# A change to a kernel

A Trainium2 kernel in Tile. Each change is traced through the code before it is run; then its result is given, and at the end why.

## The inputs

From the reference program:

~~~python
D_MODEL = 1024
BATCH = 1
SEQ = 128
DEPTH = 1
DEC_BATCH = 1
DEC_SEQ = 512
PAST_LEN = 128
GRID_W = 64
N_HEADS = 8
HEAD_K = 128
HEAD_V = 128
QK_DIM = N_HEADS * HEAD_K
V_DIM = N_HEADS * HEAD_V
QKV_DIM = 2 * QK_DIM + V_DIM
CHUNK = 64
SHORT_CONV = 5
CONV_DIM = 512
CONV_WIDTH = 31
FF_DIM = ((8 * D_MODEL // 3 + 255) // 256) * 256
IN_DIM = QKV_DIM + V_DIM + 4 * N_HEADS + 2 * CONV_DIM + 2 * D_MODEL
SPLITS = (QKV_DIM, QKV_DIM + V_DIM, QKV_DIM + V_DIM + 4 * N_HEADS,
          QKV_DIM + V_DIM + 4 * N_HEADS + 2 * CONV_DIM)
EPS = 1e-6
kernel_name = "hybrid_deltanet_conformer_diffusion_step"
_first_inputs = setup_inputs
_narrow_inputs = setup_inputs
~~~

The reference program's inputs, by name, type and shape:

~~~text
x_prompt: float32 [1, 128, 1024]
x_sample: float32 [1, 512, 1024]
state_delta: float32 [1, 1, 2, 8, 128, 128]
c: float32 [1, 1024]
c_ctx: float32 [1024]
w_ada: float32 [1, 1024, 6144]
b_ada: float32 [1, 6144]
norm1: float32 [1, 1024]
w_in: float32 [1, 1024, 7200]
conv_qkv: float32 [1, 5, 3072]
a_log: float32 [1, 2, 8]
dt_bias: float32 [1, 2, 8]
norm_o: float32 [1, 128]
w_a_out: float32 [1, 1024, 1024]
conv_dw: float32 [1, 31, 512]
b_dw: float32 [1, 512]
ln_g: float32 [1, 512]
ln_b: float32 [1, 512]
w_b_out: float32 [1, 512, 1024]
w_o: float32 [1, 1024, 1024]
norm2: float32 [1, 1024]
w_gu: float32 [1, 1024, 5632]
w_down: float32 [1, 2816, 1024]
norm_f: float32 [1024]
~~~

## The kernel

This version passes the check below. Parts that the changes do not touch are left out, as marked.

~~~python
import math
from contextlib import ExitStack
from itertools import chain
import concourse.bass as bass
from concourse import mybir
from concourse.masks import make_identity
from concourse._compat import with_exitstack
F32 = mybir.dt.float32
F32R = mybir.dt.float32r
F16 = mybir.dt.float16
I32 = mybir.dt.int32
AF = mybir.ActivationFunctionType
ALU = mybir.AluOpType
PSUM = bass.MemoryType.PSUM
DRAM = bass.MemoryType.DRAM
P = 128
D = 1024
NK = D // P
H = 8
NCH = 5
COLS = 644
HALF = 322
OFF = [0, 130, 258, 386, 514]
SPANS = [(0, 128), (130, 512)]
FF = 2816
NF = FF // P
CW = 31
EPS = 1e-6
NEG = -1.0e30
C_Z, C_AB, C_GLU, C_GATE = 3072, 4096, 4128, 5152
GRP = ((0, 4), (4, 1))
CONV_RATE = 5
PRI_A, PRI_B = 800, 400
def chain_late(make):
    yield from make()
@with_exitstack
def hybrid_step(ctx, tc, I, O, dbg=None):
    nc = tc.nc
    es = ctx.enter_context
    V, S_, G, PE = nc.vector, nc.scalar, nc.gpsimd, nc.tensor
    sb = es(tc.tile_pool(name="sb", bufs=1))
    dr = es(tc.tile_pool(name="dr", bufs=1, space=DRAM))
    ps = es(tc.tile_pool(name="ps", bufs=4, space=PSUM))
    BUFS = {"wr": 2, "wl": 2, "wh": 2, "sub": 3, "H": 4, "K": 4, "Q": 3, "C": 4, "F": 2, "dd": 4, "v2": 3, "S": 2, "y32": 2}
    SIZE = {"wr": 1024, "wl": 1024, "wh": 1024, "sub": 1024, "H": 4 * COLS, "K": 4 * COLS,
            "Q": 4 * COLS, "C": 2 + COLS, "F": COLS, "dd": 256, "v2": 512, "S": 512, "y32": 512}
    def T_(tag, name, dt=F32, cols=None):
        return sb.tile([P, cols or SIZE[tag]], dt, tag=tag, name=name, bufs=BUFS[tag])
    def const(name, shape, dt=F32):
        return sb.tile(list(shape), dt, name=name, bufs=1)
    def mm_ps():
        return ps.tile([P, 512], F32, tag="mm", name="mm")
    def sm_ps(dt=F32):
        return ps.tile([P, 512], dt, tag="sm", name="sm")
    def g3(ap, a):
        return ap.rearrange("p (a b) -> p a b", a=a)
    def bc(ap, shape):
        return ap.to_broadcast(shape)
    def dump(name, ap):
        if dbg is not None and name in dbg:
            nc.sync.dma_start(out=dbg[name], in_=ap.bitcast(F32) if ap.dtype == F32R else ap)
    def split(hi, lo, x, lo_eng=None):
        S_.activation(hi, x, AF.Copy)
        (lo_eng or V).tensor_tensor(out=lo, in0=x, in1=hi.bitcast(F32), op=ALU.subtract)
    def order(ins, before):
        tc.add_manual_dep(ins.ins, before.ins.name,
                          mybir.DependencyInfo(mybir.DependencyClass.NoSync, mybir.DependencyReason.DATA),
                          reason="order")
    def load_w(src, lo_eng=None, after=None):
        a, b = src.shape[1], src.shape[2]
        n = a * b
        wr = T_("wr", "wr")
        ld = nc.sync.dma_start(out=g3(wr[:, :n], a), in_=src)
        if after is not None:
            order(ld, after)
        wh = T_("wh", "wh", F32R)
        wl = T_("wl", "wl", F32R)
        split(wh[:, :n], wl[:, :n], wr[:, :n], lo_eng or G)
        return g3(wh[:, :n], a), g3(wl[:, :n], a)
    def cols_of(w, c0, n=P):
        return w[:, c0:c0 + n].rearrange("(k p) c -> p k c", p=P)
    def proj(w, xh, xl, nk):
        pp = (mm_ps(), mm_ps())
        wh, wl = w
        for kt in range(nk):
            for j, (a, b) in enumerate(((wh, xh), (wh, xl), (wl, xh))):
                for hf in range(2):
                    PE.matmul(pp[hf][:, :HALF], a[:, kt, :],
                              b[kt // 4][:, kt % 4, hf * HALF:(hf + 1) * HALF],
                              start=(kt == 0 and j == 0), stop=(kt == nk - 1 and j == 2))
        return pp
    def halves(pp, ap):
        for hf in range(2):
            yield pp[hf][:, :HALF], ap[:, hf * HALF:(hf + 1) * HALF]
    def rms_scale(out, ss, n):
        V.tensor_scalar(out=out, in0=ss, scalar1=1.0 / n, scalar2=EPS, op0=ALU.mult, op1=ALU.add)
        G.tensor_tensor(out=out, in0=out, in1=bc(mhalf, list(out.shape)), op=ALU.pow)
    x_rows = [I["x_prompt"][0]] + [I["x_sample"][0, 128 * i:128 * i + 128] for i in range(4)]
    w_in, w_ada = I["w_in"][0], I["w_ada"][0]
    wao, wbo, wo, wgu, wd = (I[k][0] for k in ("w_a_out", "w_b_out", "w_o", "w_gu", "w_down"))
    def load_x(n):
        t = T_("Q", f"x{n}")
        x3 = g3(t[:, :2560], NCH)
        c = slice(512 * n, 512 * n + 512)
        nc.sync.dma_start(out=x3[:, 0, :], in_=I["x_prompt"][0][:, c])
        nc.sync.dma_start(out=x3[:, 1:, :], in_=I["x_sample"][0][:, c].rearrange("(i p) c -> p i c", p=P))
        return x3
    rows = T_("dd", "rows")[:, :P]
    G.memset(rows, 0.0)
    for k, (nm, n) in enumerate((("c_ctx", 8), ("c", 8), ("norm1", 8), ("norm2", 8))):
        src = I[nm] if nm == "c_ctx" else I[nm][0]
        nc.sync.dma_start(out=rows[8 * k:8 * k + 8, :], in_=src.rearrange("(a b) -> a b", b=P))
    xs = [load_x(0), load_x(1)]
# ... lines 114 to 129 left out
    gdr = dr.tile([2, 2, D], F32, name="gdr")
    gcd = dr.tile([2, H, NCH, P], F32, name="gcd")
    ogd = dr.tile([H, P, COLS], F32, name="ogd")
    zd = dr.tile([H, P, COLS], F32, name="zd")
    tgd = dr.tile([2 * NK, P, COLS], F32, name="tgd")
    ucd = dr.tile([4, P, COLS], F32, name="ucd")
    atd = dr.tile([2, 2, NCH, P, 2, P], F32, name="atd")
# ... lines 137 to 159 left out
    for n in range(2):
        for i in range(NCH):
# ... lines 162 to 167 left out
            if i % 2 == 0:
                S_.activation(dst, g3(pt, 4), AF.Copy)
            else:
                V.tensor_copy(dst, g3(pt, 4))
    for pr in range(4):
        ws = []
        for j in range(2):
            w = T_("K" if j == 0 else "Q", f"wada{pr}{j}")[:, :2048].rearrange("p (k c) -> p k c", k=NK)
            nc.sync.dma_start(out=w, in_=cols_of(w_ada, 1024 * j + 256 * pr, 256))
            ws.append(w)
# ... lines 178 to 233 left out
    NY = NCH * 32
# ... lines 235 to 241 left out
    def exact_exp(out, x, tmp):
        n = x.shape[1]
        k, r, u = (tmp[:, j * n:(j + 1) * n] for j in range(3))
        ki = tmp[:, 3 * n:4 * n].bitcast(I32)
        V.tensor_scalar(out=r, in0=x, scalar1=-87.0, scalar2=87.0, op0=ALU.max, op1=ALU.min)
        V.tensor_scalar(out=k, in0=r, scalar1=1.4426950408889634, scalar2=12582912.0, op0=ALU.mult, op1=ALU.add)
        V.tensor_scalar(out=k, in0=k, scalar1=12582912.0, scalar2=None, op0=ALU.subtract)
# ... lines 249 to 255 left out
    for c0, cn in GRP:
# ... lines 257 to 261 left out
        V.tensor_scalar(out=y[:, c0:c0 + cn, 1, :], in0=pt[:, :cn, 32:48], scalar1=-1.0, scalar2=None, op0=ALU.mult)
    V.scalar_tensor_tensor(out=ex[:, :NY], in0=yf, scalar=-1.0, in1=yf, op0=ALU.mult, op1=ALU.min)
    etmp = T_("sub", "etmp")
    exact_exp(ex, ex, etmp)
# ... lines 266 to 271 left out
    NT = 8
# ... lines 273 to 279 left out
    NG = 2 * H * NCH
    def v4(ap):
        return ap.rearrange("p (d h c) -> p d h c", d=2, h=H)
# ... lines 283 to 293 left out
    for d in range(2):
        sg = 1 if d == 0 else -1
        a, b = (0, -1) if d == 0 else (0, -1)
        G.affine_select(out=tri[:, 0, d, :], in_=tri[:, 0, d, :], pattern=[[sg, P]], compare_op=ALU.is_ge,
                        fill=0.0, base=0, channel_multiplier=-sg)
        G.affine_select(out=tri[:, 1, d, :], in_=tri[:, 1, d, :], pattern=[[-sg, P]], compare_op=ALU.is_gt,
                        fill=0.0, base=0, channel_multiplier=sg)
        G.affine_select(out=tri[:, 2, d, :], in_=tri[:, 2, d, :], pattern=[[0, P]], compare_op=ALU.is_ge,
                        fill=0.0, base=(63 if d == 0 else -64), channel_multiplier=-sg)
        G.affine_select(out=maskadd[:, d, :], in_=maskadd[:, d, :], pattern=[[sg, P]], compare_op=ALU.is_ge,
                        fill=NEG, base=0, channel_multiplier=-sg)
        o4 = off16[:, d, :].rearrange("p (b r) -> p b r", b=4)
        G.affine_select(out=o4, in_=o4, pattern=[[32 * sg, 4], [0, 32]], compare_op=ALU.is_gt, fill=0.0,
                        base=(0 if d == 0 else -31), channel_multiplier=-sg)
    V.tensor_tensor(out=tri[:, 2], in0=tri[:, 0], in1=tri[:, 2], op=ALU.subtract)
    dec = const("dec", [P, 3, NG])
# ... lines 310 to 312 left out
    for d in range(2):
        r = slice(40 * d, 40 * d + 40)
        for k in range(3):
            PE.matmul(pg[:, 80 * k + 40 * d:80 * k + 40 * d + 40], tri[:, k, d, :], g[:, r], start=True, stop=True)
    ones = T_("dd", "ones")[:, :P]
    G.memset(ones, 1.0)
    PE.matmul(pg[:, 240:320], ones, g, start=True, stop=True)
    V.tensor_copy(gc, pg[:, 160:240])
    V.tensor_tensor(out=bcol, in0=lb, in1=gc, op=ALU.subtract)
# ... lines 322 to 336 left out
    NX = 3
    L16 = [const(f"L16{i}", [P, 4, P], F16) for i in range(6)]
    XA = [const(f"XA{i}", [P, 4, P], F16) for i in range(NX)]
    XB = [const(f"XB{i}", [P, 4, P], F16) for i in range(NX)]
    for t in XA + XB:
        G.memset(t, 0.0)
    def proj_in(col, after=None):
        return proj(load_w(cols_of(w_in, col), after=after), hh, hl, NK)
    def conv_silu(pp, ct, out):
# ... lines 346 to 356 left out
        S_.activation(ci[:, :n], acc[:, :n], AF.Tanh, scale=0.5)
        out = acc if out is None else out
        V.scalar_tensor_tensor(out=out[:, :n], in0=ci[:, :n], scalar=1.0, in1=acc[:, :n], op0=ALU.add, op1=ALU.mult)
        return out
    def t_chunks(src, fn):
        for c0, cn in GRP:
            pt = g3(sm_ps(), 4)
            for c in range(cn):
                PE.transpose(pt[:, c, :], src(c0 + c), ident)
            fn(c0, cn, pt[:, :cn, :])
    sj = const("sj", [P, P], F16)
    class Head:
        pass
    def head_qkv(h, T):
        kt_ = T_("K", "K")
        k3 = kt_.rearrange("p (a b) -> p a b", a=4)
        T.q2 = k3[:, 0, :]
        T.kT, T.ktok, T.vtok = (k3[:, j, :640].rearrange("p (c i) -> p c i", c=NCH) for j in (1, 2, 3))
        ssq = sb.tile([P, 2, NCH], F32, tag="ssq", name="ssq", bufs=4)
        T.rn = rn = sb.tile([P, 2, NCH], F32, tag="rn", name="rn", bufs=4)
        got = G.memset(k3[:, 3, 640:], 0.0)
        def take(j, keep):
            def fn(c0, cn, pt):
                for c in range(cn):
                    S_.activation(sj, pt[:, c, :], AF.Square, accum_out=ssq[:, j, c0 + c:c0 + c + 1])
                if keep is not None:
                    S_.activation(keep[:, c0:c0 + cn, :], pt, AF.Copy)
            return fn
        def norm(j):
            V.tensor_scalar(out=rn[:, j], in0=ssq[:, j], scalar1=4 * EPS, scalar2=None, op0=ALU.add)
            G.tensor_tensor(out=rn[:, j], in0=rn[:, j], in1=bc(mhalf, [P, NCH]), op=ALU.pow)
        k2 = conv_silu(proj_in(1024 + 128 * h, got), 8 + h, None)
        flush()
        yield 7.0
        pp = proj_in(128 * h, got)
        t_chunks(lambda c: k2[:, OFF[c]:OFF[c] + P], take(1, T.ktok))
        norm(1)
        V.tensor_tensor(out=T.ktok, in0=T.ktok, in1=bc(rn[:, 1, :].unsqueeze(2), [P, NCH, P]), op=ALU.mult)
        conv_silu(pp, h, T.q2)
        yield 9.0
        pp = proj_in(2048 + 128 * h, got)
        t_chunks(lambda c: T.q2[:, OFF[c]:OFF[c] + P], take(0, None))
        norm(0)
        t_chunks(lambda c: T.ktok[:, c, :],
                 lambda c0, cn, pt: S_.activation(T.kT[:, c0:c0 + cn, :], pt, AF.Copy))
        v2 = conv_silu(pp, 16 + h, None)
        late.append(lambda: t_chunks(
            lambda c: v2[:, OFF[c]:OFF[c] + P],
            lambda c0, cn, pt: S_.activation(T.vtok[:, c0:c0 + cn, :], pt, AF.Copy, scale=0.5)))
        yield 9.0
    late = []
    def flush():
        while late:
            late.pop(0)()
    def v5(t):
        return t[:, :2560].rearrange("p (d h c i) -> p d h c i", d=2, h=2, c=NCH)
    def pair_prep(p, TT, R):
# ... lines 414 to 416 left out
        for j_ in range(2):
            h = 2 * p + j_
            T = TT[j_]
# ... lines 420 to 427 left out
            for c0 in range(0, NCH, 2):
                pt = g3(sm_ps(), 4)
                cc = range(c0, min(c0 + 2, NCH))
                for c in cc:
                    j = 2 * (c - c0)
                    PE.matmul(pt[:, j, :], T.kT[:, c, :], T.kT[:, c, :], start=True, stop=True)
                    PE.matmul(pt[:, j + 1, :], T.kT[:, c, :], T.q2[:, OFF[c]:OFF[c] + P], start=True, stop=True)
                for c in cc:
                    j = 2 * (c - c0)
# ... lines 437 to 440 left out
            for d in range(2):
                v = Bn[:, d, j_]
                G.affine_select(out=v, in_=v, pattern=[[0, NCH], [1, P]], compare_op=ALU.not_equal, fill=-1.0,
                                base=0, channel_multiplier=-1)
            yield 12.0
        Cc = T_("sub", "Cc").rearrange("p (n c) -> p n c", n=32)
        G.memset(Cc[:, 20:, :], 0.0)
# ... lines 448 to 451 left out
        M = T_("sub", "M").rearrange("p (n c) -> p n c", n=32)
        V.transpose(out=M, in_=Cc.rearrange("p n c -> p c n"))
        Xf = T_("sub", "X")
        X = Xf.rearrange("p (n c) -> p n c", n=32)
        G.affine_select(out=X, in_=M, pattern=[[1, 32], [-1, 32]], compare_op=ALU.is_gt, fill=0.0, base=0,
                        channel_multiplier=0)
        tmp = sb.tile([P, 256], F32, tag="stmp", name="stmp", bufs=1)
# ... lines 459 to 465 left out
        T1 = T_("sub", "T1").rearrange("p (n c) -> p n c", n=32)
        T2 = T_("sub", "T2").rearrange("p (n c) -> p n c", n=32)
        V.transpose(out=T1, in_=X.rearrange("p r c -> p c r"))
        V.transpose(out=T2, in_=X)
        yield 25.0
        Bd = Bt[:, :2560].rearrange("p (d n i) -> p d n i", d=2, n=10)
        def invert(k, lane):
# ... lines 473 to 475 left out
            if k < 4:
# ... lines 477 to 480 left out
                def v(t):
                    return t
            else:
                parts = ((0, 2, 0, 8), (2, 2, 1, 8))
                B4, off = Bd[:, :, 8:10, :], off16.unsqueeze(2)
                shape = [P, 2, 2, P]
                def v(t):
                    return t.rearrange("p (a b) i -> p a b i", a=2)
            blocks = [B4[:, j, :] if k < 4 else B4[:, j // 2, j % 2, :] for j in range(4)]
            G.tensor_tensor(out=v(ct), in0=B4, in1=bc(off, shape), op=ALU.mult)
            for o, cnt, d, n0 in parts:
                n0 += 10 * d
                for b in range(4):
                    r = slice(32 * b, 32 * b + 32)
                    for dst, src in ((xa, T1 if d == 0 else T2), (xb, T2 if d == 0 else T1)):
                        S_.activation(dst[r, o:o + cnt, 32 * b:32 * b + 32],
                                      src[r, :, n0:n0 + cnt].rearrange("p o n -> p n o"), AF.Copy)
            yield
            def mm4(lhs, rhs):
                pt = g3(sm_ps(), 4)
                for j in range(4):
                    PE.matmul(pt[:, j, :], lhs[j], rhs[:, j, :], start=True, stop=True)
                return pt
            def l4(t):
                return [t[:, j, :] for j in range(4)]
            S_.activation(a, mm4(l4(ct), xa), AF.Copy)
            S_.activation(atr, mm4(l4(xa), ct), AF.Copy)
            yield
            V.tensor_tensor(out=zt, in0=mm4(l4(a), xb), in1=xb, op=ALU.add)
            S_.activation(a2, mm4(l4(atr), a), AF.Copy)
            yield
            V.tensor_tensor(out=yt, in0=mm4(l4(a2), zt), in1=zt, op=ALU.add)
            yield
            ptr = g3(sm_ps(F16), 4)
            for j in range(4):
                PE.transpose(ptr[:, j, :], yt[:, j, :], ident16)
            y32 = g3(T_("y32", "y32"), 4)
            S_.activation(y32, ptr, AF.Copy)
            yield
            V.tensor_tensor(out=rr, in0=mm4(blocks, y32), in1=bc(ident.unsqueeze(1), [P, 4, P]), op=ALU.add)
            yield
            V.tensor_tensor(out=B4, in0=v(mm4(l4(rr), yt)), in1=v(yt), op=ALU.add)
            yield
        lanes = [chain(*(invert(k, lane) for k in range(lane, 5, NX))) for lane in range(NX)]
        while lanes:
            for ln in list(lanes):
                if next(ln, 0) == 0:
                    lanes.remove(ln)
                else:
                    yield 1.5
        R.Y1 = Bn
    def pair_scan(p, TT, R):
        Y1 = R.Y1
        R.oacc = oacc = sb.tile([P, 2, NCH, P], F32, tag="oacc", name="oacc", bufs=1)
        S = None
        seen = set()
        DJ = [(d, j) for d in range(2) for j in range(2)]
        def q4(ap):
            return ap.rearrange("p (d j i) -> p d j i", d=2, j=2)
        for step in range(NCH):
            ck = (0, 0) if step == 0 else (step, NCH - step)
            first = step == 0
            at = q4(aux_at[step % 2])
            for d in range(2):
                nc.sync.dma_start(out=at[:, d], in_=atd[p % 2, d, ck[d]])
            if step == 1:
                S = q4(T_("S", "S"))
                for d in range(2):
                    nc.sync.dma_start(out=S[:, d], in_=I["state_delta"][0, 0, d, 2 * p:2 * p + 2]
                                      .rearrange("h k v -> k h v"))
            if not first:
                r = q4(T_("v2", "r"))
                pr = q4(sm_ps())
                for d, j in DJ:
                    PE.matmul(pr[:, d, j, :], TT[j].kT[:, ck[d], :], S[:, d, j, :], start=True, stop=True)
                for d, j in DJ:
                    c, h = ck[d], 2 * p + j
                    V.scalar_tensor_tensor(out=r[:, d, j, :], in0=pr[:, d, j, :], scalar=neg_eg[:, d, h, c:c + 1],
                                           in1=TT[j].vtok[:, c, :], op0=ALU.mult, op1=ALU.add)
                pq = q4(sm_ps())
                for d, j in DJ:
                    PE.matmul(pq[:, d, j, :], TT[j].q2[:, OFF[ck[d]]:OFF[ck[d]] + P], S[:, d, j, :],
                              start=True, stop=True)
                for d, j in DJ:
                    c, h = ck[d], 2 * p + j
                    if (j, c) not in seen:
                        seen.add((j, c))
                        S_.activation(oacc[:, j, c, :], pq[:, d, j, :], AF.Copy, scale=eg[:, d, h, c:c + 1])
                    else:
                        V.scalar_tensor_tensor(out=oacc[:, j, c, :], in0=pq[:, d, j, :], scalar=eg[:, d, h, c:c + 1],
                                               in1=oacc[:, j, c, :], op0=ALU.mult, op1=ALU.add)
            pv = q4(sm_ps())
            for d, j in DJ:
                rhs = TT[j].vtok[:, ck[d], :] if first else r[:, d, j, :]
                PE.matmul(pv[:, d, j, :], Y1[:, d, j, ck[d], :], rhs, start=True, stop=True)
            vn = q4(T_("v2", "vn"))
            S_.activation(vn, pv, AF.Copy)
            if step != NCH - 1:
                vw = q4(T_("v2", "vw"))
                for d in range(2):
                    V.tensor_tensor(out=vw[:, d], in0=pv[:, d],
                                    in1=bc(wk[:, d, 2 * p:2 * p + 2, ck[d]:ck[d] + 1], [P, 2, P]), op=ALU.mult)
                pS = q4(sm_ps())
                for d, j in DJ:
                    PE.matmul(pS[:, d, j, :], TT[j].ktok[:, ck[d], :], vw[:, d, j, :], start=True, stop=True)
                Sn = q4(T_("S", "Sn"))
                if first:
                    S_.activation(Sn, pS, AF.Copy)
                    for d in range(2):
                        nc.sync.dma_start(out=O["new_state_delta"][0, 0, d, 2 * p:2 * p + 2]
                                          .rearrange("h k v -> k h v"), in_=Sn[:, d])
                else:
                    for d, j in DJ:
                        V.scalar_tensor_tensor(out=Sn[:, d, j, :], in0=S[:, d, j, :],
                                               scalar=egl[:, d, 2 * p + j, ck[d]:ck[d] + 1], in1=pS[:, d, j, :],
                                               op0=ALU.mult, op1=ALU.add)
                    S = Sn
            po = q4(sm_ps())
            for d, j in DJ:
                PE.matmul(po[:, d, j, :], at[:, d, j, :], vn[:, d, j, :], start=True, stop=True)
            for d in range(2):
                o = oacc[:, :, ck[d], :]
                if first and d == 0:
                    S_.activation(o, po[:, d], AF.Copy)
                else:
                    V.tensor_tensor(out=o, in0=po[:, d], in1=o, op=ALU.add)
            yield 10.0
    def pair_out(p, TT, R):
        oacc = R.oacc
        so = sb.tile([P, 3, 2, NCH], F32, tag="so", name="so", bufs=2)
        sso, cq, fo = so[:, 0], so[:, 1], so[:, 2]
        for j in range(2):
            for c in range(NCH):
                S_.activation(sj, oacc[:, j, c, :], AF.Square, accum_out=sso[:, j, c:c + 1])
            V.tensor_scalar(out=cq[:, j, :], in0=TT[j].rn[:, 0, :], scalar1=128.0 ** -0.5, scalar2=None, op0=ALU.mult)
        V.tensor_tensor(out=fo, in0=cq, in1=cq, op=ALU.mult)
        V.tensor_tensor(out=fo, in0=fo, in1=sso, op=ALU.mult)
        V.tensor_scalar(out=fo, in0=fo, scalar1=1.0 / 128, scalar2=EPS, op0=ALU.mult, op1=ALU.add)
        G.tensor_tensor(out=fo, in0=fo, in1=bc(mhalf.unsqueeze(2), [P, 2, NCH]), op=ALU.pow)
        V.tensor_tensor(out=fo, in0=fo, in1=cq, op=ALU.mult)
        for j in range(2):
            V.tensor_tensor(out=oacc[:, j], in0=oacc[:, j], in1=bc(fo[:, j].unsqueeze(2), [P, NCH, P]), op=ALU.mult)
        yield 3.0
        for j in range(2):
            t = T_("C", "onT")
            G.memset(t[:, 128:130], 0.0)
            G.memset(t[:, 642:644], 0.0)
            pl = sm_ps()
            for c in range(1, NCH):
                PE.transpose(pl[:, 128 * c - 128:128 * c], oacc[:, j, c, :], ident)
            S_.activation(t[:, 130:642], pl, AF.Copy, scale=vC[:, 72:73])
            pl = sm_ps()
            PE.transpose(pl[:, :P], oacc[:, j, 0, :], ident)
            S_.activation(t[:, 0:128], pl[:, :P], AF.Copy, scale=vC[:, 72:73])
            nc.sync.dma_start(out=ogd[2 * p + j], in_=t[:, :COLS])
            yield 4.0
    def tap(k, t4):
        return vB[:, 4 * k + t4:4 * k + t4 + 1]
    def glu(t4):
        u = T_("F", "u")
        tu = T_("C", "tu")[:, :COLS]
        for s, d in halves(proj_in(C_GLU + 512 + 128 * t4), tu):
            S_.activation(d, s, AF.Tanh, scale=0.5)
        yield 7.0
        for hf, (s, d) in enumerate(halves(proj_in(C_GLU + 128 * t4), u)):
            V.scalar_tensor_tensor(out=d, in0=tu[:, hf * HALF:(hf + 1) * HALF], scalar=1.0, in1=s,
                                   op0=ALU.add, op1=ALU.mult)
        conv_q.append(glu_conv(t4, u))
        yield 7.0
    def glu_conv(t4, u):
        acc = T_("F", "uacc")
        V.tensor_scalar(out=acc, in0=u, scalar1=tap(15, t4), scalar2=vB[:, 124 + t4:125 + t4],
                        op0=ALU.mult, op1=ALU.add)
        ug = u[:, 130:642].rearrange("p (r w) -> p r w", w=64)
        ag = acc[:, 130:642].rearrange("p (r w) -> p r w", w=64)
        for k in range(CW):
            dl = k - 15
            if dl == 0:
                continue
            a0, a1 = max(0, -dl), max(0, dl)
            V.scalar_tensor_tensor(out=acc[:, a0:128 - a1], in0=u[:, a0 + dl:128 - a1 + dl], scalar=tap(k, t4),
                                   in1=acc[:, a0:128 - a1], op0=ALU.mult, op1=ALU.add)
            if t4 < 2:
                V.scalar_tensor_tensor(out=ag[:, :, a0:64 - a1], in0=ug[:, :, a0 + dl:64 - a1 + dl],
                                       scalar=tap(k, t4), in1=ag[:, :, a0:64 - a1], op0=ALU.mult, op1=ALU.add)
            elif abs(dl) < 8:
                lo, hi = 130 + 64 * a0, 642 - 64 * a1
                V.scalar_tensor_tensor(out=acc[:, lo:hi], in0=u[:, lo + 64 * dl:hi + 64 * dl], scalar=tap(k, t4),
                                       in1=acc[:, lo:hi], op0=ALU.mult, op1=ALU.add)
            yield
        nc.sync.dma_start(out=ucd[t4], in_=acc)
    conv_q = []
    def conv_some(n):
        while n > 0 and conv_q:
            if next(conv_q[0], 0) is None:
                n -= 1
            else:
                conv_q.pop(0)
    def gate_z(h):
        pz = proj_in(C_Z + 128 * h)
        t = T_("C", "tz")[:, :COLS]
        for s, d in halves(pz, t):
            S_.activation(d, s, AF.Tanh, scale=0.5)
        for s, d in halves(pz, t):
            V.scalar_tensor_tensor(out=d, in0=d, scalar=1.0, in1=s, op0=ALU.add, op1=ALU.mult)
        nc.sync.dma_start(out=zd[h], in_=t)
        yield 7.0
    def gate_m(m):
        t = T_("C", "tgt")[:, :COLS]
        for s, d in halves(proj_in(C_GATE + 128 * m), t):
            S_.activation(d, s, AF.Tanh, scale=0.5)
        nc.sync.dma_start(out=tgd[m], in_=t)
        yield 7.0
    def ada_round(r):
        pa = sm_ps()
        for kt in range(NK):
            for hf in range(2):
                w = T_("sub", "wada")
                c0 = 2048 * r + 1024 * hf
                nc.sync.dma_start(out=w, in_=w_ada[128 * kt:128 * kt + 128, c0:c0 + 1024])
                for g in range(2):
                    gg = 2 * hf + g
                    PE.matmul(pa[32 * gg:32 * gg + 32, :], sc[:, kt, :], w[:, 512 * g:512 * g + 512],
                              start=(kt == 0), stop=(kt == NK - 1), tile_position=(0, 32 * gg))
            if kt % 2 == 1:
                yield 4.0
        br = T_("C", "br")[:, :512]
        for g in range(4):
            c0 = 2048 * r + 512 * g
            nc.sync.dma_start(out=br[32 * g:32 * g + 32, :], in_=I["b_ada"][0, c0:c0 + 512].partition_broadcast(32))
        V.tensor_tensor(out=br, in0=pa, in1=br, op=ALU.add)
        pt = g3(sm_ps(), 4)
        for cc in range(4):
            PE.transpose(pt[:, cc, :], br[:, 128 * cc:128 * cc + 128], ident)
        for q in range(2):
            if r == 1:
                V.tensor_copy(mod2B[:, 4 * q:4 * q + 4, :], pt[:, :, 64 + 32 * q:66 + 32 * q])
                nc.sync.dma_start(out=gdr[0, :, 512 * q:512 * q + 512], in_=br[32 * q:32 * q + 2, :])
            else:
                V.scalar_tensor_tensor(out=mod2A[:, 4 * q:4 * q + 4, :], in0=pt[:, :, 32 * q:32 * q + 2], scalar=1.0,
                                       in1=bc(vC[:, 24 + 4 * q:28 + 4 * q].unsqueeze(2), [P, 4, 2]),
                                       op0=ALU.add, op1=ALU.mult)
                nc.sync.dma_start(out=gdr[1, :, 512 * q:512 * q + 512], in_=br[64 + 32 * q:66 + 32 * q, :])
        yield 4.0
    aux = T_("Q", "aux")
    aux_at = [aux[:, 512 * k:512 * k + 512] for k in range(2)]
    L16 += [aux[:, 1024 + 256 * k:1280 + 256 * k].bitcast(F16).rearrange("p (a b) -> p a b", a=4) for k in range(6)]
    TT = [Head() for _ in range(H)]
    for h in range(2):
        for _ in head_qkv(h, TT[h]):
            pass
    flush()
    FILL = [[gate_z(h) for h in range(5)],
            [gate_z(5), gate_z(6), gate_z(7), gate_m(0), gate_m(1)],
            [glu(0), glu(1), gate_m(2)],
            [glu(2), glu(3)] + [gate_m(m) for m in range(3, 9)],
            [ada_round(1)] + [gate_m(m) for m in range(9, 16)]]
    def with_priority(gen, off):
        while True:
            with tc.high_priority(offset=off):
                w = next(gen, None)
            if w is None:
                return
            yield w
    def weave(*streams):
        live = list(streams)
        while live:
            st = min(live, key=lambda t: t[1])
            w = next(st[0], None)
            if w is None:
                live.remove(st)
                continue
            st[1] += w
            if st[2]:
                flush()
                conv_some(CONV_RATE)
    Rs = [Head() for _ in range(4)]
    for p in range(-1, 4):
        A, B, M = [], [], [*FILL[p + 1]]
        if p >= 0:
            T2 = TT[2 * p:2 * p + 2]
            A = [with_priority(chain(pair_scan(p, T2, Rs[p]), chain_late(lambda: pair_out(p, T2, Rs[p]))), PRI_A)]
        if p < 3:
            B = [with_priority(pair_prep(p + 1, TT[2 * p + 2:2 * p + 4], Rs[p + 1]), PRI_B)]
        heads = [head_qkv(2 * p + 4 + j, TT[2 * p + 4 + j]) for j in range(2)] if p < 2 else []
        stA, stB = [chain(*A), 0.0, False], [chain(*B), 0.0, False]
        def late_heads():
            for w in stA[0]:
                pass
            for hd in heads:
                yield from hd
            flush()
        weave(stA, stB, [chain(*M, late_heads()), 0.0, True])
    conv_some(1000)
    uc = g3(T_("Q", "uc"), 4)
    for t4 in range(4):
        nc.sync.dma_start(out=uc[:, t4, :], in_=ucd[t4])
    for i in range(NCH):
        pt = sm_ps()
        for t4 in range(4):
            PE.transpose(pt[:, 128 * t4:128 * t4 + 128], uc[:, t4, OFF[i]:OFF[i] + P], ident)
        st = sb.tile([P, 10], F32, tag="st", name="st", bufs=2)
        V.bn_stats(out=st[:, 0:6], in_=pt)
        V.bn_aggr(out=st[:, 6:8], in_=st[:, 0:6])
        V.tensor_scalar(out=st[:, 8:9], in0=st[:, 7:8], scalar1=EPS, scalar2=None, op0=ALU.add)
        G.tensor_tensor(out=st[:, 8:9], in0=st[:, 8:9], in1=mhalf, op=ALU.pow)
        z = T_("v2", "zn")
        V.tensor_scalar(out=z, in0=pt, scalar1=st[:, 6:7], scalar2=st[:, 8:9], op0=ALU.subtract, op1=ALU.mult)
        p2 = sm_ps()
        for t4 in range(4):
            PE.transpose(p2[:, 128 * t4:128 * t4 + 128], z[:, 128 * t4:128 * t4 + 128], ident)
        for t4 in range(4):
            S_.activation(uc[:, t4, OFF[i]:OFF[i] + P], p2[:, 128 * t4:128 * t4 + 128], AF.Identity,
                          scale=vC[:, 64 + t4:65 + t4], bias=vC[:, 68 + t4:69 + t4])
    G.memset(uc[:, :, 128:130], 0.0)
    G.memset(uc[:, :, 642:644], 0.0)
    sh = [g3(T_("Q", "sh", F32R), 4)]
    sl = [g3(T_("Q", "sl", F32R), 4)]
    for t4 in range(4):
        t = T_("F", "tsw")
        S_.activation(t, uc[:, t4, :], AF.Tanh)
        V.scalar_tensor_tensor(out=t, in0=t, scalar=1.0, in1=uc[:, t4, :], op0=ALU.add, op1=ALU.mult)
        split(sh[0][:, t4, :], sl[0][:, t4, :], t)
    dump("sconv", sh[0])
    oh = [g3(T_("K", f"oh{q}", F32R), 4) for q in range(2)]
    ol = [g3(T_("K", f"ol{q}", F32R), 4) for q in range(2)]
    for h in range(H):
        t = T_("C", "zin")[:, :COLS]
        nc.sync.dma_start(out=t, in_=zd[h])
        on = T_("C", "on")[:, :COLS]
        nc.sync.dma_start(out=on, in_=ogd[h])
        V.tensor_tensor(out=on, in0=on, in1=t, op=ALU.mult)
        split(oh[h // 4][:, h % 4, :], ol[h // 4][:, h % 4, :], on)
    adas = ada_round(2)
    mh = [g3(T_("H", f"mh{q}", F32R), 4) for q in range(2)]
    ml = [g3(T_("H", f"ml{q}", F32R), 4) for q in range(2)]
    for m in range(NK):
        ta, tb = T_("C", "ta")[:, :COLS], T_("F", "tb")
        nc.sync.dma_start(out=ta, in_=tgd[m])
        nc.sync.dma_start(out=tb, in_=tgd[NK + m])
        for t, y in ((ta, proj(load_w(cols_of(wao, 128 * m)), oh, ol, NK)),
                     (tb, proj(load_w(cols_of(wbo, 128 * m)), sh, sl, 4))):
            for s, d in halves(y, t):
                V.scalar_tensor_tensor(out=d, in0=d, scalar=1.0, in1=s, op0=ALU.add, op1=ALU.mult)
        V.tensor_tensor(out=ta, in0=ta, in1=tb, op=ALU.add)
        split(mh[m // 4][:, m % 4, :], ml[m // 4][:, m % 4, :], ta)
        next(adas, 0)
    for _ in adas:
        pass
    for q in range(2):
        dump(f"m{q}", mh[q])
    x1 = [load_x(0), load_x(1)]
    g1b = T_("Q", "g1b")[:, :2 * D].rearrange("p (r c) -> p r c", r=2)
    for r in range(2):
        nc.sync.dma_start(out=g1b[:, r, :], in_=gdr[0, r].partition_broadcast(P))
    V.tensor_scalar(out=g1b, in0=g1b, scalar1=0.5, scalar2=None, op0=ALU.mult)
    h2h = [g3(T_("K", f"h2h{q}", F32R), 4) for q in range(2)]
    h2l = [g3(T_("K", f"h2l{q}", F32R), 4) for q in range(2)]
    for t in h2h + h2l:
        G.memset(t[:, :, 128:130].bitcast(F32), 0.0)
        G.memset(t[:, :, 642:644].bitcast(F32), 0.0)
    def acc_ps():
        return [sm_ps() if i < 4 else mm_ps() for i in range(NCH)]
    def tok_proj(w, row0, nk, n, xh, xl, done, tail, lo_eng=None):
        acc = acc_ps()
        ng = (nk + 1) // 2
        ws = {}
        def mms(i, q):
            c = slice(OFF[i], OFF[i] + P)
            wh, wl = ws[q]
            for k2 in range(wh.shape[1]):
                kt = 2 * q + k2
                for j, (a, b) in enumerate(((xh, wh), (xh, wl), (xl, wh))):
                    PE.matmul(acc[i], a[kt // 4][:, kt % 4, c], b[:, k2, :], start=(kt == 0 and j == 0),
                              stop=(kt == nk - 1 and j == 2))
        for q in range(ng):
            r0 = row0 + 256 * q
            r1 = min(r0 + 256, row0 + 128 * nk)
            ws[q] = load_w(w[r0:r1, 512 * n:512 * n + 512].rearrange("(k p) c -> p k c", p=P), lo_eng)
            if q < ng - tail:
                for i in range(NCH):
                    mms(i, q)
        for i in range(NCH):
            for q in range(ng - tail, ng):
                mms(i, q)
            done(i, acc[i])
    def residual(gb_, n, i, pt):
        t = T_("C", "tr")[:, :512]
        xv = x1[n][:, i, :]
        V.tensor_tensor(out=t, in0=pt, in1=gb_[:, 0 if i == 0 else 1, 512 * n:512 * n + 512], op=ALU.mult)
        V.tensor_tensor(out=xv, in0=xv, in1=t, op=ALU.add)
        return t, xv
    def sumsq(t, xv, n, i):
        S_.activation(t, xv, AF.Square, accum_out=ss[:, i, n:n + 1])
        if n == 1:
            s = s1[:, i:i + 1]
            V.tensor_tensor(out=s, in0=ss[:, i, 0:1], in1=ss[:, i, 1:2], op=ALU.add)
            rms_scale(s, s, D)
    def after_wo(n):
        def done(i, pt):
            t, xv = residual(g1b, n, i, pt)
            sumsq(t, xv, n, i)
            if n == 0:
                return
            r = 0 if i == 0 else 1
            c = slice(OFF[i], OFF[i] + P)
            for q in range(2):
                xn = T_("v2", "xn")
                V.tensor_scalar(out=xn, in0=x1[q][:, i, :], scalar1=s1[:, i:i + 1], scalar2=None, op0=ALU.mult)
                pt2 = mm_ps()
                for k in range(4):
                    PE.transpose(pt2[:, 128 * k:128 * k + 128], xn[:, 128 * k:128 * k + 128], ident)
                hf = T_("S", "hf")
                for k in range(4):
                    kk = 4 * q + k
                    src, dst = pt2[:, 128 * k:128 * k + 128], hf[:, 128 * k:128 * k + 128]
                    if k % 2 == 0:
                        V.tensor_scalar(out=dst, in0=src, scalar1=mod2A[:, kk, r:r + 1],
                                        scalar2=mod2B[:, kk, r:r + 1], op0=ALU.mult, op1=ALU.add)
                    else:
                        S_.activation(dst, src, AF.Identity, scale=mod2A[:, kk, r:r + 1],
                                      bias=mod2B[:, kk, r:r + 1])
                split(h2h[q][:, :, c], h2l[q][:, :, c], g3(hf, 4))
        return done
    for n in range(2):
        tok_proj(wo, 0, NK, n, mh, ml, after_wo(n), 2)
    for q in range(2):
        dump(f"h2{q}", h2h[q])
    g2b = T_("Q", "g2b")[:, :2 * D].rearrange("p (r c) -> p r c", r=2)
    for r in range(2):
        nc.sync.dma_start(out=g2b[:, r, :], in_=gdr[1, r].partition_broadcast(P))
    nfb = T_("sub", "nfb")
    nc.sync.dma_start(out=nfb, in_=I["norm_f"].partition_broadcast(P))
    def after_down(n, last):
        def done(i, pt):
            t, xv = residual(g2b, n, i, pt)
            if not last:
                return
            sumsq(t, xv, n, i)
            if n == 1:
                y = T_("sub", "yo")
                for q in range(2):
                    V.scalar_tensor_tensor(out=y[:, 512 * q:512 * q + 512], in0=x1[q][:, i, :],
                                           scalar=s1[:, i:i + 1], in1=nfb[:, 512 * q:512 * q + 512],
                                           op0=ALU.mult, op1=ALU.mult)
                dst = O["y_prompt"][0] if i == 0 else O["y_sample"][0, 128 * i - 128:128 * i]
                nc.sync.dma_start(out=dst, in_=y)
        return done
    f0 = 0
    for part, nf in enumerate((8, 8, 6)):
        fh = [g3(T_("H", f"fh{q}", F32R), 4) for q in range(2)]
        fl = [g3(T_("H", f"fl{q}", F32R), 4) for q in range(2)]
        for f in range(nf):
            pgt, pup = (proj(load_w(cols_of(wgu, FF * j + 128 * (f0 + f))), h2h, h2l, NK) for j in range(2))
            t = T_("C", "ft")[:, :COLS]
            for s, d in halves(pgt, t):
                S_.activation(d, s, AF.Silu)
            for s, d in halves(pup, t):
                V.tensor_tensor(out=d, in0=d, in1=s, op=ALU.mult)
            split(fh[f // 4][:, f % 4, :], fl[f // 4][:, f % 4, :], t)
        for n in range(2):
            tok_proj(wd, 128 * f0, nf, n, fh, fl, after_down(n, part == 2), 1, V)
        f0 += nf
_INS = ["x_prompt", "x_sample", "state_delta", "c", "c_ctx", "w_ada", "b_ada", "norm1", "w_in",
        "conv_qkv", "a_log", "dt_bias", "norm_o", "w_a_out", "conv_dw", "b_dw", "ln_g", "ln_b",
        "w_b_out", "w_o", "norm2", "w_gu", "w_down", "norm_f"]
_OUTS = {"y_prompt": (1, 128, 1024), "y_sample": (1, 512, 1024),
         "new_state_delta": (1, 1, 2, 8, 128, 128)}
def kernel(**inputs):
    import numpy as np
    import concourse.bacc as bacc
    import concourse.tile as tile
    from concourse.bass_utils import run_bass_kernel_spmd
    nc = bacc.Bacc("TRN2", target_bir_lowering=False, num_devices=1)
    arrays, ins, outs = {}, {}, {}
    for name in _INS:
        a = np.ascontiguousarray(inputs[name])
        arrays["in_" + name] = a
        ins[name] = nc.dram_tensor("in_" + name, a.shape, mybir.dt.from_np(a.dtype), kind="ExternalInput").ap()
    for name, shape in _OUTS.items():
        outs[name] = nc.dram_tensor("out_" + name, shape, F32, kind="ExternalOutput").ap()
    with tile.TileContext(nc, schedule_with_timeline_sim=True) as tc:
        hybrid_step(tc, ins, outs)
    r = run_bass_kernel_spmd(nc, [arrays], core_ids=[0])
    return tuple(r.results[0]["out_" + name] for name in _OUTS)
~~~

## The check

Each version is built for the chip and then run in the instruction-level simulator with its race detector on. The run must end, and the outputs must be finite and agree with the reference within bounds. A version can fail by a data race, a semaphore race, a deadlock, NaN or inf, wrong values, a read of memory that it has not written, or a refusal by the build. The simulator fills memory that was never written with NaN and refuses most reads of bytes that still belong to an earlier tile. Tile gives a tile its slot at its first write; tiles of one tag take their slots in the order in which the code first writes them, while other ready work may be reordered; a deadlock over slots is found when the kernel is built.

## Change 1, to the kernel above

~~~diff
--- before.py
+++ after.py
@@ -726,15 +726,11 @@
     aux_at = [aux[:, 512 * k:512 * k + 512] for k in range(2)]
     L16 += [aux[:, 1024 + 256 * k:1280 + 256 * k].bitcast(F16).rearrange("p (a b) -> p a b", a=4) for k in range(6)]
     TT = [Head() for _ in range(H)]
-    for h in range(2):
-        for _ in head_qkv(h, TT[h]):
-            pass
-    flush()
-    FILL = [[gate_z(h) for h in range(5)],
-            [gate_z(5), gate_z(6), gate_z(7), gate_m(0), gate_m(1)],
-            [glu(0), glu(1), gate_m(2)],
-            [glu(2), glu(3)] + [gate_m(m) for m in range(3, 9)],
-            [ada_round(1)] + [gate_m(m) for m in range(9, 16)]]
+    Rs = [Head() for _ in range(4)]
+    fill = [gate_z(h) for h in range(H)] + [gate_m(m) for m in range(2)] + [glu(t4) for t4 in range(4)]
+    fill += [gate_m(m) for m in range(2, 16)]
+    fill = chain(*fill)
+    done = set()
     def with_priority(gen, off):
         while True:
             with tc.high_priority(offset=off):
@@ -742,35 +738,47 @@
             if w is None:
                 return
             yield w
-    def weave(*streams):
-        live = list(streams)
-        while live:
-            st = min(live, key=lambda t: t[1])
-            w = next(st[0], None)
-            if w is None:
-                live.remove(st)
-                continue
+    def scans():
+        for p in range(4):
+            T2 = TT[2 * p:2 * p + 2]
+            while ("prep", p) not in done:
+                yield 0
+            yield from with_priority(pair_scan(p, T2, Rs[p]), PRI_A)
+            done.add(("scan", p))
+            yield from with_priority(pair_out(p, T2, Rs[p]), PRI_A)
+    def preps():
+        for p in range(4):
+            while ("heads", p) not in done or (p >= 2 and ("scan", p - 2) not in done):
+                yield 0
+            yield from with_priority(pair_prep(p, TT[2 * p:2 * p + 2], Rs[p]), PRI_B)
+            done.add(("prep", p))
+    def mains():
+        for p in range(4):
+            while p >= 2 and ("scan", p - 2) not in done:
+                w = next(fill, None)
+                flush()
+                if w is not None:
+                    conv_some(CONV_RATE)
+                yield w or 0
+            for j in range(2):
+                for w in head_qkv(2 * p + j, TT[2 * p + j]):
+                    conv_some(CONV_RATE)
+                    yield w
+            flush()
+            done.add(("heads", p))
+        for w in fill:
+            conv_some(CONV_RATE)
+            yield w
+    live = [[g(), 0.0] for g in (scans, preps, mains)]
+    while live:
+        st = min(live, key=lambda t: t[1])
+        w = next(st[0], None)
+        if w is None:
+            live.remove(st)
+        elif w > 0:
             st[1] += w
-            if st[2]:
-                flush()
-                conv_some(CONV_RATE)
-    Rs = [Head() for _ in range(4)]
-    for p in range(-1, 4):
-        A, B, M = [], [], [*FILL[p + 1]]
-        if p >= 0:
-            T2 = TT[2 * p:2 * p + 2]
-            A = [with_priority(chain(pair_scan(p, T2, Rs[p]), chain_late(lambda: pair_out(p, T2, Rs[p]))), PRI_A)]
-        if p < 3:
-            B = [with_priority(pair_prep(p + 1, TT[2 * p + 2:2 * p + 4], Rs[p + 1]), PRI_B)]
-        heads = [head_qkv(2 * p + 4 + j, TT[2 * p + 4 + j]) for j in range(2)] if p < 2 else []
-        stA, stB = [chain(*A), 0.0, False], [chain(*B), 0.0, False]
-        def late_heads():
-            for w in stA[0]:
-                pass
-            for hd in heads:
-                yield from hd
-            flush()
-        weave(stA, stB, [chain(*M, late_heads()), 0.0, True])
+        else:
+            st[1] = min(t[1] for t in live if t is not st) + 0.01
     conv_some(1000)
     uc = g3(T_("Q", "uc"), 4)
     for t4 in range(4):
@@ -811,7 +819,7 @@
         nc.sync.dma_start(out=on, in_=ogd[h])
         V.tensor_tensor(out=on, in0=on, in1=t, op=ALU.mult)
         split(oh[h // 4][:, h % 4, :], ol[h // 4][:, h % 4, :], on)
-    adas = ada_round(2)
+    adas = chain(ada_round(1), ada_round(2))
     mh = [g3(T_("H", f"mh{q}", F32R), 4) for q in range(2)]
     ml = [g3(T_("H", f"ml{q}", F32R), 4) for q in range(2)]
     for m in range(NK):
@@ -824,6 +832,7 @@
                 V.scalar_tensor_tensor(out=d, in0=d, scalar=1.0, in1=s, op0=ALU.add, op1=ALU.mult)
         V.tensor_tensor(out=ta, in0=ta, in1=tb, op=ALU.add)
         split(mh[m // 4][:, m % 4, :], ml[m // 4][:, m % 4, :], ta)
+        next(adas, 0)
         next(adas, 0)
     for _ in adas:
         pass
~~~

### Trace

1. Hunks in order.
   - Hunk 1 drops the eager heads 0 and 1 and the `FILL` lists. It builds one `fill` chain of 8 `gate_z`, `gate_m` 0-1, `glu` 0-3 and `gate_m` 2-15. Tags touched are C, F, wr/wh/wl and PSUM mm.
   - Hunk 2 replaces `weave` with `scans`, `preps` and `mains`, gated by the set `done`. It touches K, Q, `rn`, `oacc`, `atd`, sm, and C through `late`. It also changes when `conv_some(5)` runs relative to the `glu` steps, which concerns tag F with 2 slots.
   - Hunk 3 moves `ada_round(1)` beside `ada_round(2)`, touching sub, C, sm, `mod2B` and `gdr[0]`.
   - Hunk 4 adds a second `next(adas, 0)` per trip.

2. Can the Python loop stick or raise? `min(...)` over an empty list needs the last live generator to yield 0. `scans` yields 0 only while prep p is missing, and then `preps` is live. `preps` yields 0 only for heads or an earlier scan, and their producers are then live. `mains` yields 0 only for a scan. The chain heads 0, prep 0, scan 0, heads 2 always advances, and the 0.01 increments climb past the other times. `invert` yields None, but the lane loop turns that into `yield 1.5`. Closed by those gates.

3. Head 4 takes head 0's K and `rn` slots (4 each). Is `rn` still read afterwards? `pair_out` reads `TT[j].rn[:, 0, :]` before its first yield. After the last `yield 10.0`, the next call of `scans` ends `pair_scan`, runs `done.add(("scan", p))` and enters `pair_out` up to `yield 3.0`, all in one `next`. The reads of `rn` are therefore written before `mains` can see the flag. After its head is done, K is read only in prep and scan. Closed.

4. `oacc` has one slot, but `scans` runs `pair_out(p)` before `pair_scan(p + 1)`. `atd[p % 2]` is reused only after `("scan", p - 2)`, so its reads come first in the code and dependency tracking orders the rewrite. `R.Y1` is read by scan p only. Its tile is allocated in left-out lines, but prep p is again held behind scan p-2.

5. `late`: `mains` calls no `flush()` between two heads. `head_qkv` flushes after its first `conv_silu`, before its first yield, and `mains` flushes after the pair. `vtok` is therefore filled before `("heads", p)` is added. The slots inside `conv_silu` are left out, but the old code ran heads 0 and 1 in the same sequence. The two added `onT` tiles depend only on `oacc` and sm, and leave through their DMA. No cycle shows.

6. Tag F: `BUFS["F"] = 2`, carrying `u` and `uacc`. `glu` writes `u` in its second segment, then `conv_q.append(glu_conv(t4, u))`. `uacc` is first written at the first `next` of that generator. Conv t4 reads `u` and updates `acc` to its last tap, then stores `acc` by `dma_start(out=ucd[t4], in_=acc)`. Both slots are needed until the end. Question: does each `uacc` precede the next-but-one tile in code order?

7. Calls of `conv_some(5)`, numbered from the one after glu 0's second segment: `CW` = 31 with `dl == 0` skipped gives 30 yields per conv, so six calls. Call 1 starts conv 0, which reaches 30 at call 6. Call 7 ends conv 0 and writes `uacc1`. Call 13 ends conv 1 and writes `uacc2`. Call 19 starts conv 3. The write of `u` in a main step comes before that step's call. So `u2` needs step 8 or later and `u3` needs step 14 or later.

8. The old order, as a control on this count: glu 0 second = 1, glu 1 = 2 and 3, `gate_m(2)` = 4, six head segments = 5-10, glu 2 = 11 and 12, glu 3 = 13 and 14. `u2` is at 12 and `u3` at 14, just after `uacc2` at 13. The old code meets the condition exactly. `gate_m(2)` is the step that makes it.

9. The new order has no gate between the glus. Without heads in between, `u3` is at step 7. With one pair of heads (6 segments) it is at 13, and with two pairs at 19. Where do the heads fall?
   - A head weighs 7 + 9 + 9 = 25, so `mains` reaches the p = 2 wait at time 100.
   - Prep 0 starts near 50. Its printed yields are 24 + 25 + 35 × 1.5 = 101.5, so it ends near 151.5. Scan 0 adds 50 and ends near 201.5.
   - `mains` takes fill steps at 100, 107, ..., 198, which is 15 steps: 10 gates, glu 0 (2), glu 1 (2) and glu 2's first segment.
   - At 205 come heads 4 and 5, ending at 255.
   - Prep 1 runs from 151.5 to 253 and scan 1 ends near 303. From 255 `mains` again draws fill: glu 2's second at 255, glu 3's first at 262, its second at 269, all before heads 6.

   One pair falls between. Parts of `pair_prep` are left out, but an extra weight there only lengthens the waits and puts more glus into one of them.

10. Code order of F with these times: `u0` (step 1), `uacc0` (call 1), `u1` (step 3), `uacc1` (call 7), `u2` (step 5 + 6 = 11), `u3` (step 13, before its call), then call 13 ends conv 1 and writes `uacc2`.
    - Slots: when conv 1 finishes, `u1` and `uacc1` free both. `u2` and `u3` are next in code order and take them.
    - `uacc2` then has no slot. `u2` is released only after conv 2, which must write `uacc2` first. `u3` is released only after conv 3, which stands behind conv 2 and needs `uacc3`.
    - Could reordering save it? First writes within one tag keep code order, so `uacc2` cannot overtake `u3`. Priority does not change that.

    The cycle is closed. With no pair between, `u1`, `u2` and `u3` would all precede `uacc1`, which is stuck too.

11. Remaining places. `ada_round(1)` writes `mod2B` and `gdr[0]`; their printed readers, `after_wo` and `g1b`, come after `for _ in adas: pass`. Each round yields five times, and 16 `next` calls plus the drain finish both. Between the halves `pa` holds one sm slot, while `proj` uses mm. `sc` was already read this late by `ada_round(2)`. No further fault.

12. Weighing: the generators, K, `rn`, `oacc` and the moved ada round close. Tag F does not: its two slots go to `u2` and `u3` while `uacc2`, needed to release `u2`, comes after them. This depends on code order and not on engine timing, so the build should be expected to report a deadlock over slots before any value is computed.

Verdict before the run: it deadlocks (chance of passing: 4 in 100).

### Result

The version deadlocked.

~~~text
DeadlockException: Deadlock detected!
Tile uacc_4876 (needed by I-4877, InstTensorScalarPtr from kernel.py::652) is waiting for a slot of tag 'F' of pool 'sb' (bufs=2); all of that tag's slots are held by u_3483, u_4637.
Tile wada_8206 (needed by I-8207, InstDMACopy from kernel.py::700) is waiting for a slot of tag 'sub' of pool 'sb' (bufs=3); all of that tag's slots are held by wada_8194, wada_8198, wada_8202.
Tile h2h0_9056 (needed by I-9060, InstMemset from kernel.py::849) is waiting for a slot of tag 'K' of pool 'sb' (bufs=4); all of that tag's slots are held by oh0_8030, oh1_8031, ol0_8032, ol1_8033.
Tile ta_8488 (needed by I-8490, InstDMACopy from kernel.py::827) is waiting for a slot of tag 'C' of pool 'sb' (bufs=4); all of that tag's slots are held by br_8456, ta_8094, ta_8226, ta_8357.
Tile wh_8288 (needed by I-8290, InstActivation from kernel.py::63) is waiting for a slot of tag 'wh' (without tag= or offset=, a tile's tag is its name) of pool 'sb' (bufs=2); all of that tag's slots are held by wh_8156, wh_8232.
Tile wr_8417 (needed by I-8418, InstDMACopy from kernel.py::73) is waiting for a slot of tag 'wr' (without tag= or offset=, a tile's tag is its name) of pool 'sb' (bufs=2); all of that tag's slots are held by wr_8286, wr_8361.
If the tiles on a line above must be live at the same time, raise bufs= for their tag or give some of them another tag.
  line 971, in kernel: with tile.TileContext(nc, schedule_with_timeline_sim=True) as tc:
~~~

## Trying a fix

Step 10 found this: `uacc_4876` matches its `uacc2`, and `u_3483` and `u_4637` match `u2` and `u3`, which fill both slots of tag F. As long as `u` and `uacc` share tag F with two slots, a repair must start each convolution's `uacc` before the next `u` is written, wherever the heads fall.

~~~diff
--- before.py
+++ after.py
@@ -643,4 +643,6 @@
             S_.activation(d, s, AF.Tanh, scale=0.5)
         yield 7.0
+        while len(conv_q) > 1:
+            conv_some(1)
         for hf, (s, d) in enumerate(halves(proj_in(C_GLU + 128 * t4), u)):
             V.scalar_tensor_tensor(out=d, in0=tu[:, hf * HALF:(hf + 1) * HALF], scalar=1.0, in1=s,
~~~

When the queue shrinks to one entry, the same `conv_some(1)` that pops the finished convolution starts the next, so its `uacc` precedes the new `u`. A lone entry has already been started by `conv_some(CONV_RATE)`. Tag F then alternates `u` and `uacc` in two slots, and no space is added. The other waits likely follow from the missing `ucd`. A second fault in tags C or Q, hidden behind left-out lines, is the remaining risk. Chance of passing: 86 in 100.

The patched version passed the check.

The run confirms that the patched order builds and gives values within bounds; it was not run on a chip. The patch cures the fault. By the counted schedule the loop makes one pass, before `u3`, so it pulls one first tap of conv 2 ahead of that write; other timings could bring more taps forward. The message prints that two `u` tiles hold tag F while a `uacc` waits; it gives no `t4`, so the names `u2`, `u3` and `uacc2` come from the count in step 10.

## Why change 1 failed

Within one tag, slots go out in the order of the first writes in the code, a rule that comes from the stated check. So with two slots each conv's `uacc` has to precede the next `u`. Before the change `gate_m(2)` and six head segments kept that order, with `u3` at step 14, just after call 13.

On a chip. The build stops while the instructions are being ordered, so no program exists and nothing reaches a chip.

The trace in hindsight. Steps 6 to 10 decided it, and they hold. The recount agrees: six calls per conv, prep weight 24 + 25 + 52.5 = 101.5, 15 fill steps from 100 to 198, then `u2` at 11 and `u3` at 13.

Step 5 is false in "The two added `onT` tiles": the change adds none; `pair_out` already wrote two per pair.

Step 9 rested partly on the left-out lines of `pair_prep`, as it said.

The patched version passed with the generators, the `rn` and `oacc` handling and the moved `ada_round(1)` in place, so the other waits were knock-on and the check found no second fault. No run tested those hunks alone.

To carry over. When a change reorders generators that feed a delayed work queue, write out the first writes of each shared tag in code order and check that a consumer's second tile comes before later producers can fill the slots. Count the queue's drain calls against the producer steps, because a filler step such as `gate_m(2)` may be what keeps the order legal.
